# Rotary half-swap moved from partition-shifted ScalarE copies to GpSimd-issued SBUF DMAs, with new staging buffers and a repacked scratch tile

A Trainium2 kernel in raw Bass, reviewed for correctness before it was run.

## The reference

~~~python
import jax, jax.numpy as jnp
from jax import lax
import numpy as np
D_MODEL = 1024
BATCH = 1
SEQ = 512
DEPTH = 2
CHUNK = 64
D_MIX = D_MODEL
HEAD_DIM = 64
N_Q_HEADS = 8
N_KV_HEADS = 2
GQA_GROUP = N_Q_HEADS // N_KV_HEADS
D_ATTN = N_Q_HEADS * HEAD_DIM
D_KV = N_KV_HEADS * HEAD_DIM
WINDOW = 128
WINDOW_CHUNKS = WINDOW // CHUNK
ROPE_THETA = 10000.0
D_LRU = D_MIX - D_ATTN
LRU_BLOCKS = 8
LRU_BLOCK_DIM = D_LRU // LRU_BLOCKS
LRU_CONV_WIDTH = 4
LRU_C = 8.0
D_IN_PROJ = D_ATTN + 2 * D_KV + 2 * D_LRU
D_FF = 3 * D_MODEL
FFN_CONV_WIDTH = 3
N_MOD = 6
NORM_EPS = 1e-6
MASK_VALUE = -1e30
kernel_name = "hybrid_swa_sink_rglru_convffn_sandwich_adaln"
def rms_norm(x, g):
    x32 = x.astype(jnp.float32)
    y = x32 * lax.rsqrt(jnp.mean(x32 * x32, axis=-1, keepdims=True) + NORM_EPS)
    return (y * g.astype(jnp.float32)).astype(x.dtype)
def causal_dwconv(x, w, b):
    k_width = w.shape[0]
    seq = x.shape[1]
    xp = jnp.pad(x, ((0, 0), (k_width - 1, 0), (0, 0)))
    y = b
    for j in range(k_width):
        y = y + w[j] * xp[:, j:j + seq]
    return y
def rope_tables(positions):
    inv_freq = ROPE_THETA ** (-jnp.arange(0, HEAD_DIM, 2, dtype=jnp.float32) / HEAD_DIM)
    ang = positions.astype(jnp.float32)[..., None] * inv_freq
    return jnp.cos(ang)[:, :, None, :], jnp.sin(ang)[:, :, None, :]
def apply_rope(t, cos, sin):
    t32 = t.astype(jnp.float32)
    t1, t2 = t32[..., :HEAD_DIM // 2], t32[..., HEAD_DIM // 2:]
    return jnp.concatenate([t1 * cos - t2 * sin, t2 * cos + t1 * sin], axis=-1).astype(t.dtype)
def band_chunks(t):
    n_chunks = t.shape[1]
    parts = []
    for j in range(WINDOW_CHUNKS - 1, -1, -1):
        parts.append(jnp.pad(t, ((0, 0), (j, 0), (0, 0), (0, 0), (0, 0)))[:, :n_chunks])
    return jnp.concatenate(parts, axis=2)
def sliding_window_attention(q, k, v, sinks):
    bsz, seq = q.shape[0], q.shape[1]
    n_chunks = seq // CHUNK
    qc = q.reshape(bsz, n_chunks, CHUNK, N_KV_HEADS, GQA_GROUP, HEAD_DIM)
    kb = band_chunks(k.reshape(bsz, n_chunks, CHUNK, N_KV_HEADS, HEAD_DIM))
    vb = band_chunks(v.reshape(bsz, n_chunks, CHUNK, N_KV_HEADS, HEAD_DIM))
    scores = jnp.einsum('bnqhgd,bnkhd->bnhgqk', qc, kb,
                        preferred_element_type=jnp.float32) * (HEAD_DIM ** -0.5)
    chunk_ids = jnp.arange(n_chunks)[:, None]
    key_back = (WINDOW_CHUNKS - 1) - jnp.arange(WINDOW_CHUNKS * CHUNK) // CHUNK
    valid = (chunk_ids - key_back[None, :]) >= 0
    scores = jnp.where(valid[None, :, None, None, None, :], scores, MASK_VALUE)
    sink = jnp.broadcast_to(sinks.astype(jnp.float32).reshape(1, 1, N_KV_HEADS, GQA_GROUP, 1, 1),
                            scores.shape[:-1] + (1,))
    probs = jax.nn.softmax(jnp.concatenate([scores, sink], axis=-1), axis=-1)[..., :-1]
    out = jnp.einsum('bnhgqk,bnkhd->bnqhgd', probs.astype(v.dtype), vb)
    return out.reshape(bsz, seq, D_ATTN)
def rg_lru(x, w_a, b_a, w_x, b_x, lam):
    bsz, seq = x.shape[0], x.shape[1]
    xb = x.reshape(bsz, seq, LRU_BLOCKS, LRU_BLOCK_DIM)
    r = jax.nn.sigmoid((jnp.einsum('bsnd,nde->bsne', xb, w_a).reshape(bsz, seq, D_LRU) + b_a).astype(jnp.float32))
    i = jax.nn.sigmoid((jnp.einsum('bsnd,nde->bsne', xb, w_x).reshape(bsz, seq, D_LRU) + b_x).astype(jnp.float32))
    log_a = -LRU_C * r * jax.nn.softplus(-lam.astype(jnp.float32))
    a = jnp.exp(log_a)
    b = jnp.sqrt(-jnp.expm1(2.0 * log_a)) * (i * x.astype(jnp.float32))
    def combine(left, right):
        a_l, b_l = left
        a_r, b_r = right
        return a_l * a_r, a_r * b_l + b_r
    _, h = lax.associative_scan(combine, (a, b), axis=1)
    return h.astype(x.dtype)
def hybrid_mixer(h, cos, sin, w_in, sinks, conv_w, conv_b, w_a, b_a, w_x, b_x, lam,
                 g_attn, g_lru, w_out):
    bsz, seq = h.shape[0], h.shape[1]
    proj = h @ w_in
    q, k, v, x_lru, gate = jnp.split(
        proj, [D_ATTN, D_ATTN + D_KV, D_ATTN + 2 * D_KV, D_ATTN + 2 * D_KV + D_LRU], axis=-1)
    q = apply_rope(q.reshape(bsz, seq, N_Q_HEADS, HEAD_DIM), cos, sin)
    k = apply_rope(k.reshape(bsz, seq, N_KV_HEADS, HEAD_DIM), cos, sin)
    v = v.reshape(bsz, seq, N_KV_HEADS, HEAD_DIM)
    attn_out = sliding_window_attention(q, k, v, sinks)
    lru_out = rg_lru(causal_dwconv(x_lru, conv_w, conv_b), w_a, b_a, w_x, b_x, lam) \
        * jax.nn.gelu(gate, approximate=True)
    merged = jnp.concatenate([rms_norm(attn_out, g_attn), rms_norm(lru_out, g_lru)], axis=-1)
    return merged @ w_out
def conv_ffn(h, w_up, conv_w, conv_b, w_down):
    u = causal_dwconv(h @ w_up, conv_w, conv_b)
    g, val = jnp.split(u, 2, axis=-1)
    return (jax.nn.gelu(g, approximate=True) * val) @ w_down
def setup_inputs(seed: int = 0) -> dict:
    key = jax.random.key(seed)
    ks = jax.random.split(key, 26)
    def nrm(k, shape, scale):
        return jax.random.normal(k, shape, jnp.float32) * scale
    def gain(k, shape):
        return 1.0 + 0.02 * jax.random.normal(k, shape, jnp.float32)
    x = nrm(ks[0], (BATCH, SEQ, D_MODEL), 1.0)
    c = nrm(ks[1], (BATCH, D_MODEL), 1.0)
    offset = jax.random.randint(ks[2], (BATCH, 1), 0, 8192, dtype=jnp.int32)
    positions = (offset + jnp.arange(SEQ, dtype=jnp.int32)[None, :]).astype(jnp.int32)
    a8 = jax.random.uniform(ks[15], (DEPTH, D_LRU), jnp.float32, minval=0.9, maxval=0.999)
    a0 = a8 ** (1.0 / LRU_C)
    lru_lambda = jnp.log(a0) - jnp.log1p(-a0)
    return {
        "x": x,
        "c": c,
        "positions": positions,
        "ada_w": nrm(ks[3], (DEPTH, D_MODEL, N_MOD * D_MODEL), 0.5 * D_MODEL ** -0.5),
        "ada_b": nrm(ks[4], (DEPTH, N_MOD * D_MODEL), 0.02),
        "mix_pre_g": gain(ks[5], (DEPTH, D_MODEL)),
        "mix_post_g": gain(ks[6], (DEPTH, D_MODEL)),
        "w_in": nrm(ks[7], (DEPTH, D_MODEL, D_IN_PROJ), D_MODEL ** -0.5),
        "attn_sinks": nrm(ks[8], (DEPTH, N_Q_HEADS), 0.5),
        "lru_conv_w": nrm(ks[9], (DEPTH, LRU_CONV_WIDTH, D_LRU), LRU_CONV_WIDTH ** -0.5),
        "lru_conv_b": nrm(ks[10], (DEPTH, D_LRU), 0.01),
        "lru_w_a": nrm(ks[11], (DEPTH, LRU_BLOCKS, LRU_BLOCK_DIM, LRU_BLOCK_DIM), LRU_BLOCK_DIM ** -0.5),
        "lru_b_a": nrm(ks[12], (DEPTH, D_LRU), 0.01),
        "lru_w_x": nrm(ks[13], (DEPTH, LRU_BLOCKS, LRU_BLOCK_DIM, LRU_BLOCK_DIM), LRU_BLOCK_DIM ** -0.5),
        "lru_b_x": nrm(ks[14], (DEPTH, D_LRU), 0.01),
        "lru_lambda": lru_lambda,
        "grp_g_attn": gain(ks[16], (DEPTH, D_ATTN)),
        "grp_g_lru": gain(ks[17], (DEPTH, D_LRU)),
        "w_out": nrm(ks[18], (DEPTH, D_MIX, D_MODEL), D_MIX ** -0.5),
        "ffn_pre_g": gain(ks[19], (DEPTH, D_MODEL)),
        "ffn_post_g": gain(ks[20], (DEPTH, D_MODEL)),
        "ffn_w_up": nrm(ks[21], (DEPTH, D_MODEL, 2 * D_FF), D_MODEL ** -0.5),
        "ffn_conv_w": nrm(ks[22], (DEPTH, FFN_CONV_WIDTH, 2 * D_FF), FFN_CONV_WIDTH ** -0.5),
        "ffn_conv_b": nrm(ks[23], (DEPTH, 2 * D_FF), 0.01),
        "ffn_w_down": nrm(ks[24], (DEPTH, D_FF, D_MODEL), D_FF ** -0.5),
    }
def reference(x, c, positions, ada_w, ada_b, mix_pre_g, mix_post_g, w_in, attn_sinks,
              lru_conv_w, lru_conv_b, lru_w_a, lru_b_a, lru_w_x, lru_b_x, lru_lambda,
              grp_g_attn, grp_g_lru, w_out, ffn_pre_g, ffn_post_g, ffn_w_up, ffn_conv_w,
              ffn_conv_b, ffn_w_down):
    cos, sin = rope_tables(positions)
    c_act = jax.nn.silu(c)
    bsz = c.shape[0]
    for l in range(DEPTH):
        mod = (c_act @ ada_w[l] + ada_b[l]).reshape(bsz, N_MOD, D_MODEL)[:, :, None, :]
        shift_m, scale_m, gate_m = mod[:, 0], mod[:, 1], mod[:, 2]
        shift_f, scale_f, gate_f = mod[:, 3], mod[:, 4], mod[:, 5]
        h = rms_norm(x, mix_pre_g[l]) * (1.0 + scale_m) + shift_m
        y = hybrid_mixer(h, cos, sin, w_in[l], attn_sinks[l], lru_conv_w[l], lru_conv_b[l],
                         lru_w_a[l], lru_b_a[l], lru_w_x[l], lru_b_x[l], lru_lambda[l],
                         grp_g_attn[l], grp_g_lru[l], w_out[l])
        x = x + gate_m * rms_norm(y, mix_post_g[l])
        h = rms_norm(x, ffn_pre_g[l]) * (1.0 + scale_f) + shift_f
        y = conv_ffn(h, ffn_w_up[l], ffn_conv_w[l], ffn_conv_b[l], ffn_w_down[l])
        x = x + gate_f * rms_norm(y, ffn_post_g[l])
    return x
_drawn_inputs = setup_inputs
def setup_inputs(seed=0):
    import zlib
    import numpy as np
    out = dict(_drawn_inputs(seed))
    spreads = {}
    factors = {'mix_pre_g': 6.397,
     'mix_post_g': 6.074,
     'attn_sinks': 8.0,
     'lru_conv_b': 8.0,
     'lru_b_a': 8.0,
     'lru_b_x': 8.0,
     'grp_g_attn': 8.0,
     'grp_g_lru': 8.0,
     'ffn_pre_g': 5.375,
     'ffn_post_g': 7.154,
     'ffn_conv_b': 8.0}
    for name, (base, spread) in spreads.items():
        noise = np.random.default_rng([zlib.crc32(name.encode()), seed]).standard_normal(out[name].shape)
        drawn = base * np.exp(spread * noise) if base else spread * noise
        out[name] = __import__('jax').numpy.asarray(drawn.astype(out[name].dtype))
    for name, factor in factors.items():
        out[name] = (out[name] * factor).astype(out[name].dtype)
    return out
~~~

## The kernel before

This version passed the check below.

Parts that the change does not touch are left out, as marked.

~~~python
import numpy as np
import concourse.bass as bass
from concourse import mybir
from contextlib import ExitStack
P = 128
DEPTH, SEQ, D = 2, 512, 1024
CHUNK, HD, NQ, NKV = 64, 64, 8, 2
D_ATTN, D_LRU = 512, 512
DFF = 3072
EPS = 1e-6
MASK = -1e30
THETA = 10000.0
KT = D // P
AT, LT = D_ATTN // P, D_LRU // P
QT = SEQ // P
PAIRS = DFF // P
GROUPS = PAIRS // KT
PROJ = ["k"] + ["q"] * AT + ["v"] + ["x"] * LT + ["g"] * LT
NPROJ = len(PROJ)
NOUT = KT
GSTEP = 3 * KT
NCH = NPROJ + NOUT + GROUPS * GSTEP
NMOD = 6
CONVW = 4
FCONV = 3
HEADS = [j + half * AT for j in range(AT) for half in range(2)]
COLS = {}
# ... lines 28 to 34 left out
NPAR = _at
TWO_PI = 6.283185307179586
# ... lines 37 to 47 left out
PI_PARTS = _parts(TWO_PI, 11, 3)
ROUND_MAGIC = float(1.5 * 2 ** 23)
COARSE = 1024.0
# ... lines 51 to 57 left out
GRP = 6
SLOTS_W = 6
PE_SHIFT = (1, 3, 5, 7)
SLAB = GRP * P
HALF = SEQ // 2
BACK = 2
def build(nc, A):
    fp32, fp32r, i32 = mybir.dt.float32, mybir.dt.float32r, mybir.dt.int32
    ALU, ACT, AX = mybir.AluOpType, mybir.ActivationFunctionType, mybir.AxisListType
    ctx = ExitStack()
    with ctx:
# ... lines 69 to 78 left out
        def sem(name):
            return ctx.enter_context(nc.semaphore(name))
# ... lines 81 to 84 left out
        I = sb("I", [P, 4, SEQ])
# ... lines 86 to 90 left out
        hH = sb("hH", [P, KT, SEQ], fp32r)
        hL = sb("hL", [P, KT, SEQ], fp32r)
        side_raw = [at(f"side{i}", [P, KT * P], top[0] - (2 - i) * KT * SEQ * 4 + 4 * SEQ * 4) for i in range(2)]
        raw_at = top[0]
        raw = sb("raw", [P, SLOTS_W * KT * P])
        wL = at("wL", [P, SLOTS_W * KT * P], raw_at, fp32r)
        wH = sb("wH", [P, SLOTS_W * KT * P], fp32r)
        csb = sb("csb", [P, D])
        par = sb("par", [P, DEPTH, NPAR])
        mod = sb("mod", [P, DEPTH * NMOD, KT])
        fac = sb("fac", [P, DEPTH, 4, KT])
        gw = sb("gw", [P, 2 * LT, P])
        ones = sb("ones", [P, P])
        ident = sb("ident", [P, P])
        R = sb("R", [P, 4, SEQ])
        kd = sb("kd", [P, CHUNK + SEQ])
        vw = sb("vw", [P, 8, P])
        scr = sb("scr", [P, 2 * SEQ])
        work = sb("work", [P, 2 * SEQ])
        cosT = sb("cosT", [P, SEQ])
        sinT = sb("sinT", [P, SEQ])
        sq = sb("sq", [P, SEQ])
        ssqv = sb("ssqv", [P, CHUNK + SEQ])
        ssq = ssqv[:, 0:SEQ]
        tiny = sb("tiny", [P, 132])
        spl = sb("spl", [P, DEPTH, LT])
        nspl = sb("nspl", [P, DEPTH, LT])
        sp1 = sb("sp1", [P, DEPTH, LT])
        sp2 = sb("sp2", [P, DEPTH, LT])
        sp3 = sb("sp3", [P, DEPTH, LT])
        assert top[0] <= nc.sbuf_usable_end, top[0]
        ps = ctx.enter_context(nc.psum_tensor("ps", [P, 8 * SEQ], fp32))
        def bank(b, n=1):
            return ps[:, b * SEQ:(b + n) * SEQ]
        def xt(j):
            return x[:, j * SEQ:(j + 1) * SEQ]
        def yt(j):
            return y[:, j * SEQ:(j + 1) * SEQ]
        def rt(j):
            return R[:, j % 4, :]
        vwf = vw[:, :, :].rearrange("p a b -> p (a b)")
        vT = ssqv[:, :]
        Rf = R[:, :, :].rearrange("p a b -> p (a b)")
        scores = [work[:, :], adaw[:, 0, :]]
        probsT = [scr[:, :], adaw[:, 1, :]]
        swaps = [scr[:, 0:SEQ], sq[:, :]]
        sqb = [sq[:, :], work[:, SEQ:2 * SEQ]]
        sum_of = [ssq, scr[:, 0:SEQ]]
        sum_full = scr[:, SEQ:2 * SEQ]
        xsq = [Rf[:, 0:4 * HALF], Rf[:, 4 * HALF:8 * HALF]]
        x4 = x[:, :].rearrange("p (j t) -> p j t", j=KT)
        y4 = y[:, :].rearrange("p (j t) -> p j t", j=KT)
        presq = [scr[:, :], vwf, work[:, :], gw[:, :, :].rearrange("p a b -> p (a b)")]
        ada_slots = [stage[:, 10, :], stage[:, 11, :], adaw[:, 0, :], adaw[:, 1, :], vwf]
        SIDE = [l * NCH + c for l in range(DEPTH)
                for c in (NPROJ + NOUT - 2, NPROJ + NOUT - 1, NCH - 2, NCH - 1)]
        RING = [n for n in range(DEPTH * NCH) if n not in SIDE]
# ... lines 148 to 170 left out
        def block_pair(n, kt):
            if n < GRP:
                at_ = slice(kt * SLAB + n * P, kt * SLAB + (n + 1) * P)
                return wH[:, at_], wL[:, at_]
            return high_of(n)[:, kt * P:(kt + 1) * P], low_of(n)[:, kt * P:(kt + 1) * P]
        def w_no(n):
            return n - GRP + 1
        def pcol(l, name, i=0):
            c = COLS[name] + i
            return par[:, l, c:c + 1]
        mx = [tiny[:, 0:8], tiny[:, 8:16]]
        den = [tiny[:, 16:24], tiny[:, 24:32]]
        es = [tiny[:, 32:40], tiny[:, 40:48]]
        eps = tiny[:, 56:57]
        sign = tiny[:, 57:58]
        freq = tiny[:, 58:59]
        sd8 = tiny[:, 48:56]
        rs8 = tiny[:, 88:96]
        csil = tiny[:, 64:72]
        craw = tiny[:, 72:80]
        ctmp = tiny[:, 80:88]
        gain1 = tiny[:, 96:104]
        ratio = tiny[:, 104:108]
        eps_a = tiny[:, 108:112]
        var4 = tiny[:, 112:116]
        sdp, rsp = tiny[:, 116:120], tiny[:, 120:124]
        sdx, rsx = tiny[:, 124:128], tiny[:, 128:132]
        edge = sb("edge", [P, GRP, BACK])
        nil = sb("nil", [P, P], fp32r)
        w_in = [sem(f"w_in{i}") for i in range(SLOTS_W)]
        side_in = [sem("side_in0"), sem("side_in1")]
        slab_in = [sem(f"slab_in{i}") for i in range(KT)]
        slab_hi, slab_lo, group_kt = sem("slab_hi"), sem("slab_lo"), sem("group_kt")
        w_hi, w_lo = sem("w_hi"), sem("w_lo")
        chunk_done, half_done = sem("chunk_done"), sem("half_done")
        stage_in = [sem(f"stage_in{i}") for i in range(2 * KT)]
        ada_in = [sem(f"ada_in{i}") for i in range(5)]
        ada_used = sem("ada_used")
        csil_ready, csil_mm, csb_ready = sem("csil_ready"), sem("csil_mm"), sem("csb_ready")
        shift_mm, shift_ready = sem("shift_mm"), sem("shift_ready")
        early_in, params_in, gw_in = sem("early_in"), sem("params_in"), sem("gw_in")
        x_in = [sem(f"x_in{i}") for i in range(4)]
        consts, nil_ready = sem("consts"), sem("nil_ready")
        dve_self, act_self = sem("dve_self"), sem("act_self")
        c_exp, sp_exp, sp_recip, sp_ready = sem("c_exp"), sem("sp_exp"), sem("sp_recip"), sem("sp_ready")
        presq_ready, presq_used, pool_self = sem("presq_ready"), sem("presq_used"), sem("pool_self")
        ang_ready, rope_ready = sem("ang_ready"), sem("rope_ready")
        ssq_ready, cols_ready, sd_ready = sem("ssq_ready"), sem("cols_ready"), sem("sd_ready")
        lru_summed = sem("lru_summed")
        rs_ready, rb_ready = sem("rs_ready"), sem("rb_ready")
        post_summed, post_cols, post_sd = sem("post_summed"), sem("post_cols"), sem("post_sd")
        post_rs, post_rb = sem("post_rs"), sem("post_rb")
        x_half, xsq_ready, x_summed = sem("x_half"), sem("xsq_ready"), sem("x_summed")
        x_cols, x_sd, x_rs, x_rb = sem("x_cols"), sem("x_sd"), sem("x_rs"), sem("x_rb")
        sq_ready, sq_used = sem("sq_ready"), sem("sq_used")
        tmp_ready, hi_ready, lo_ready = sem("tmp_ready"), sem("hi_ready"), sem("lo_ready")
        scan_done = sem("scan_done")
        var_ready, attn_hi, attn_lo = sem("var_ready"), sem("attn_hi"), sem("attn_lo")
        lru_tmp, lru_hi, lru_lo = sem("lru_tmp"), sem("lru_hi"), sem("lru_lo")
        x_base, taps_done, rope_done = sem("x_base"), sem("taps_done"), sem("rope_done")
        v_copied, g_copied = sem("v_copied"), sem("g_copied")
        swap_ready, v_pad = sem("swap_ready"), sem("v_pad")
        gate_mm, sig_done, aT_ready, b2_ready = sem("gate_mm"), sem("sig_done"), sem("aT_ready"), sem("b2_ready")
        root_ready, gated_ready, drive_ready = sem("root_ready"), sem("gated_ready"), sem("drive_ready")
        vw_mm, vw_ready = sem("vw_mm"), sem("vw_ready")
        s_mm, s_sub, s_exp, p_ready = sem("s_mm"), sem("s_sub"), sem("s_exp"), sem("p_ready")
        pt_mm, pt_copied, o_mm, o_copied, osq_ready = sem("pt_mm"), sem("pt_copied"), sem("o_mm"), sem("o_copied"), sem("osq_ready")
        gelu_ready, l_ready, lsq_ready = sem("gelu_ready"), sem("l_ready"), sem("lsq_ready")
        out_copied = sem("out_copied")
        p_base, p_taps, p_gelu, p_mul = sem("p_base"), sem("p_taps"), sem("p_gelu"), sem("p_mul")
        pair_hi, dn_half = sem("pair_hi"), sem("dn_half")
        f_base, f_taps, f_gelu, f_mul = sem("f_base"), sem("f_taps"), sem("f_gelu"), sem("f_mul")
        act_hi, act_lo, dn_read = sem("act_hi"), sem("act_lo"), sem("dn_read")
        stored = sem("stored")
        block = ctx.enter_context(nc.Block())
        ADDS = [6, 5]
        def halves_before(l, stage):
            return l * 13 + [0, 3, 7, 10][stage]
        IN_, OUT_, UP_, DOWN_ = range(4)
        def pair_done(l, stage, h, i):
            if h == 0:
                return half_done, halves_before(l, stage) + i + 1
            first = [0, NPROJ, FFN0, NCH - GRP][stage]
            return chunk_done, l * NCH + first + 2 * i + 2
        def pair_bank(h, i):
            return bank([[0, 1, 2, 6], [3, 4, 5, 7]][h][i])
        def part_of(h):
            return slice(h * HALF, (h + 1) * HALF)
        STAT_BANK = [0, 4]
        POST_BANK = [1, 7]
        X_BANK = [6, 7]
# ... lines 262 to 267 left out
        def lru_no(l, j):
            return l * LT + j + 1
        def rope_no(l, h, i):
            return l * GRP + h * (GRP // 2) + i + 1
        def in_bank(i):
            return 6 + i % 2
        GATE_BANKS = (2, 3)
        O_BANK = 4
        VALUE_BANK = [2, 3]
# ... lines 277 to 282 left out
        FIRST_X = PROJ.index("x")
        FIRST_G = NPROJ - LT
# ... lines 285 to 289 left out
        UNITS = {}
# ... lines 291 to 294 left out
        for _g in range(GROUPS):
# ... lines 296 to 299 left out
            for _j in range(KT if _g < GROUPS - 1 else 0):
                UNITS[down_no(_g, _j)] = [_u, _u + 1]
                _u += 2
        assert _u == DEPTH * NMOD * KT, _u
        UNIT0 = 2 * KT - len(PE_SHIFT)
        IN_UNITS = range(2 * KT, 3 * KT)
        LATE_UNITS = range(3 * KT, DEPTH * NMOD * KT)
# ... lines 307 to 313 left out
        def _(sp):
# ... lines 315 to 351 left out
            for n in range(GRP + 4, 2 * GRP):
                refill(n)
            for l in range(DEPTH):
                for i in range(NCH):
                    if l == 0 and i < GRP:
# ... lines 357 to 385 left out
            for h in range(2):
                for q in range(2):
                    sp.wait_ge(x_half, 2 * (norm_half(DEPTH - 1, 1, h) - 1) + q + 1)
                    sp.dma_start(out4[:, 4 * q:4 * q + 4, part_of(h)],
                                 x4[:, 4 * q:4 * q + 4, part_of(h)]).then_inc(stored, 16)
            sp.wait_ge(stored, 16 * 4)
        @block.gpsimd
        def _(pool):
            made = 0
            def const(tile, value):
                nonlocal made
                nc.gpsimd.memset(tile, value).then_inc(consts, 1)
                made += 1
                pool.wait_ge(consts, made)
            const(ident[:, :], 0.0)
            const(ones[:, :], 1.0)
            const(eps, EPS)
            const(kd[:, 0:CHUNK], 0.0)
            for q4 in range(4):
                const(sign[32 * q4:32 * q4 + 32, :], -1.0 if q4 % 2 == 0 else 1.0)
            nc.gpsimd.affine_select(out=ident[:, :], in_=ident[:, :], compare_op=ALU.not_equal, fill=1.0,
                                    base=0, pattern=[[-1, P]], channel_multiplier=1).then_inc(consts, 1)
            GTT, GTS = nc.gpsimd.tensor_tensor, nc.gpsimd.tensor_scalar
            W = Tally(pool_self)
            def link(ins):
                W.mark(ins)
                pool.wait_ge(pool_self, W.n)
            pool.wait_ge(sp_recip, 1)
            lam = par[:, :, COLS["lam"]:COLS["lam"] + LT]
            s1, s2, s3 = sp1[:, :, :], sp2[:, :, :], sp3[:, :, :]
            link(GTT(s2, s2, s1, ALU.mult))
            link(GTT(s1, s2, s2, ALU.mult))
            link(GTS(s3, s1, 1.0 / 17, 1.0 / 15, ALU.mult, ALU.add))
            for k in range(13, 0, -2):
                link(GTT(s3, s3, s1, ALU.mult))
                link(GTS(s3, s3, 1.0 / k, 1.0, ALU.add, ALU.mult))
            link(GTT(s3, s3, s2, ALU.mult))
            link(GTS(s1, lam, -0.5, 0.0, ALU.mult, ALU.max))
            link(GTT(s3, s3, s1, ALU.add))
            link(GTS(spl[:, :, :], s3, 8.0, 0.0, ALU.mult, ALU.add))
            GTS(nspl[:, :, :], s3, -16.0, 0.0, ALU.mult, ALU.add).then_inc(sp_ready, 1)
        NCONST = 9
        @block.scalar
        def _(act):
            S = Tally(act_self)
            def self_wait():
                act.wait_ge(act_self, S.n)
            def split_step(n):
                if n is None or n >= DEPTH * NCH:
                    return
                act.wait_ge(*landed(n))
                nc.scalar.activation(high_of(n), raw_of(n), ACT.Copy).then_inc(w_hi, 1)
            def fetch_sqrt():
                nc.scalar.activation(tiny[:, 60:61], eps, ACT.Sqrt)
            def sd_step(m, src, dim, groups=1):
                act.wait_ge(cols_ready, m + 1)
                nc.scalar.activation(sd8[:, 0:groups * QT], src[:, 0:groups * QT], ACT.Sqrt, bias=eps,
                                     scale=1.0 / dim).then_inc(sd_ready, 1)
            def square(l, k, s, src):
                if s >= 2 or l or k:
                    act.wait_ge(sq_used, add_no(l, k, s) - 2)
                nc.scalar.activation(sqb[add_no(l, k, s) % 2], src, ACT.Square).then_inc(sq_ready, 1)
            def post_root(l, k, h):
                at_ = slice(2 * h, 2 * h + 2)
                if k == 0:
                    act.wait_ge(var_ready, 2 * l + h + 1)
# ... lines 452 to 460 left out
            def x_root(l, k, h):
                act.wait_ge(x_cols, norm_half(l, k, h))
                nc.scalar.activation(sdx[:, 2 * h:2 * h + 2], bank(STAT_BANK[h])[:, 2:4], ACT.Sqrt, bias=eps,
                                     scale=1.0 / D).then_inc(x_sd, 1)
            def hi_half(l, k, h, j):
# ... lines 466 to 471 left out
            act.wait_ge(consts, 2)
            nc.scalar.activation(nil[:, :], ones[:, :], ACT.Copy, scale=0.0).then_inc(nil_ready, 1)
            act.wait_ge(early_in, 48)
            nc.scalar.activation(ctmp, craw, ACT.Exp, scale=-1.0).then_inc(c_exp, 1)
# ... lines 476 to 479 left out
            act.wait_ge(csil_mm, 1)
            nc.scalar.activation(csb[:, :], bank(6, 2), ACT.Copy).then_inc(csb_ready, 1)
            act.wait_ge(params_in, 16)
            lam = par[:, :, COLS["lam"]:COLS["lam"] + LT]
# ... lines 484 to 496 left out
                                     scale=-2.0).then_inc(rope_ready, 1)
            for kt in range(KT):
                act.wait_ge(slab_in[kt], 16)
                nc.scalar.activation(slab_of(wH, kt), slab_of(raw, kt), ACT.Copy).then_inc(slab_hi, 1)
                if kt == 3:
                    rope_tables()
                act.wait_ge(shift_ready, kt + 1)
                act.wait_ge(tmp_ready, kt + 1)
                nc.scalar.activation(hH[:, kt, :], rt(kt), ACT.Identity, bias=mod[:, 0, kt:kt + 1],
                                     scale=1.0).then_inc(hi_ready, 1)
            split_step(GRP)
            def in_swaps(l, h, i):
                if i < 2:
                    cols = slice(0, 2 * HALF)
                else:
                    cols = slice(0, HALF)
                act.wait_ge(*pair_done(l, IN_, h, i))
                if rope_no(l, h, i) > 2:
                    act.wait_ge(rope_done, rope_no(l, h, i) - 2)
                if i == 2:
                    if h == 0:
                        act.wait_ge(v_pad, l + 1)
                    nc.scalar.activation(vT[:, CHUNK + h * HALF:CHUNK + (h + 1) * HALF],
                                         pair_bank(h, i)[:, HALF:2 * HALF], ACT.Copy).then_inc(v_copied, 1)
                for q4 in range(4):
                    o = q4 ^ 1
                    last = nc.scalar.activation(swaps[rope_no(l, h, i) % 2][32 * q4:32 * q4 + 32, cols],
                                                pair_bank(h, i)[32 * o:32 * o + 32, cols], ACT.Copy)
                last.then_inc(swap_ready, 1)
            for l in range(DEPTH):
                B = l * NCH
                par_l = par[:, l, :]
                def x_bias(j):
                    act.wait_ge(chunk_done, B + FIRST_X + j + 1)
                    nc.scalar.activation(xc[:, j, :], bank(in_bank(FIRST_X + j)), ACT.Identity, bias=pcol(l, "lcb", j),
                                         scale=pcol(l, "lcw", (CONVW - 1) * LT + j)).then_inc(x_base, 1)
                def gate_out(j):
                    act.wait_ge(chunk_done, B + FIRST_G + j + 1)
                    act.wait_ge(gated_ready, l * LT + j + 1)
                    if j < LT - 1:
                        nc.scalar.activation(xc[:, j, :], bank(in_bank(FIRST_G + j)), ACT.Copy).then_inc(g_copied, 1)
                    else:
                        nc.scalar.activation(xc[:, j, :], bank(in_bank(FIRST_G + j)),
                                             ACT.Gelu_apprx_tanh).then_inc(g_copied, 1)
                        fetch_sqrt()
                def gelus():
                    xcf = xc[:, 0:LT - 1, :].rearrange("p a b -> p (a b)")
                    act.wait_ge(g_copied, l * LT + LT - 1)
                    nc.scalar.activation(xcf, xcf, ACT.Gelu_apprx_tanh).then_inc(gelu_ready, 1)
                def copy_values(h):
                    act.wait_ge(vw_mm, 2 * l + h + 1)
                    nc.scalar.activation(vwf[:, h * SEQ:(h + 1) * SEQ], bank(VALUE_BANK[h]),
                                         ACT.Copy).then_inc(vw_ready, 1)
                def gate_sigmoids(j):
                    act.wait_ge(gate_mm, l * LT + j + 1)
# ... lines 552 to 569 left out
                def copy_pt(t):
                    act.wait_ge(pt_mm, l * QT + t + 1)
                    if t >= 2:
                        act.wait_ge(o_mm, l * QT + t - 1)
                    nc.scalar.activation(probsT[t % 2], bank(4, 2), ACT.Copy).then_inc(pt_copied, 1)
                def square_out(t):
                    act.wait_ge(o_mm, l * QT + t + 1)
# ... lines 577 to 579 left out
                def attn_high(t):
                    for j in range(AT):
                        last = nc.scalar.activation(mH[:, j, t * P:(t + 1) * P], bank(O_BANK)[:, j * P:(j + 1) * P],
                                                    ACT.Copy, scale=pcol(l, "g_attn", j))
                    last.then_inc(attn_hi, 1)
                def lru_square(j):
                    act.wait_ge(l_ready, l * LT + j + 1)
                    nc.scalar.activation(I[:, j, :], yt(AT + j), ACT.Square).then_inc(lsq_ready, 1)
                def lru_high(j):
                    act.wait_ge(lru_tmp, lru_no(l, j))
                    nc.scalar.activation(mH[:, AT + j, :], yt(AT + j), ACT.Copy).then_inc(lru_hi, 1)
                def out_evict(h, i):
                    act.wait_ge(*pair_done(l, OUT_, h, i))
                    if i == 0:
                        nc.scalar.activation(sum_of[h], pair_bank(h, i), ACT.Square)
                    else:
                        square(l, 0, 3 * h + i - 1, pair_bank(h, i))
                    nc.scalar.activation(y4[:, 2 * i:2 * i + 2, part_of(h)],
                                         pair_bank(h, i).rearrange("p (j t) -> p j t", j=2),
                                         ACT.Copy).then_inc(out_copied, 1)
                def pair_base(h, p):
                    act.wait_ge(*pair_done(l, UP_, h, p))
                    if p == 2:
                        act.wait_ge(p_mul, l * 6 + 3 * h + 1)
                    for c in (2 * p, 2 * p + 1):
                        col = p + (c % 2) * PAIRS
                        last = nc.scalar.activation(
                            R[:, c % 4, part_of(h)], pair_bank(h, p)[:, (c % 2) * HALF:(c % 2 + 1) * HALF],
                            ACT.Identity, bias=pcol(l, "fcb", col), scale=pcol(l, "fcw", 2 * 2 * PAIRS + col))
                    last.then_inc(p_base, 1)
# ... lines 610 to 613 left out
                def pair_high(h, p):
                    act.wait_ge(p_mul, l * 6 + 3 * h + p + 1)
                    last = nc.scalar.activation(mH[:, p, part_of(h)], I[:, 2 + p % 2, part_of(h)], ACT.Copy)
                    last.then_inc(act_hi if h else pair_hi, 1)
                O0 = B + NPROJ
# ... lines 619 to 783 left out
                pair_high(0, 2)
                if l + 1 < DEPTH:
                    act.dma_start(gw[:, :, :], A["gw"][l + 1]).then_inc(gw_in, 16)
                for p in range(3):
# ... lines 788 to 793 left out
                for g in range(GROUPS):
                    for c in range(GRP if g == 0 else 0, 2 * KT):
# ... lines 796 to 809 left out
                        if c % 2:
                            act.wait_ge(f_mul, f_no(l, u) // 2)
                            nc.scalar.activation(mH[:, p, :], I[:, 2 + p % 2, :], ACT.Copy).then_inc(act_hi, 1)
                        split_step(ring_next(n, SLOTS_W - 1))
                    if g == GROUPS - 1:
# ... lines 815 to 842 left out
                post_root(l, 1, 0)
                if l == DEPTH - 1:
                    for i in range(3):
                        down_squares(1, i)
# ... lines 847 to 885 left out
        def _(dve):
            V = Tally(dve_self)
            TT, TS, STT = nc.vector.tensor_tensor, nc.vector.tensor_scalar, nc.vector.scalar_tensor_tensor
# ... lines 889 to 893 left out
            def lo_chunk(n):
                if n is None or n >= DEPTH * NCH:
                    return
                dve.wait_ge(w_hi, w_no(n))
# ... lines 898 to 927 left out
            def post_variance(l, h):
                dve.wait_ge(post_cols, norm_half(l, 0, h))
                at_ = slice(2 * h, 2 * h + 2)
                STT(out=var4[:, at_], in0=bank(STAT_BANK[h])[:, 0:2], scalar=1.0 / D, in1=eps_a[:, at_],
                    op0=ALU.mult, op1=ALU.add).then_inc(var_ready, 1)
            def post_recip(l, k, h):
                dve.wait_ge(post_sd, norm_half(l, k, h))
                at_ = slice(2 * h, 2 * h + 2)
                nc.vector.reciprocal(rsp[:, at_], sdp[:, at_]).then_inc(post_rs, 1)
            def x_update(l, k, h, q):
# ... lines 938 to 940 left out
                for j in range(4 * q, 4 * q + 4):
                    V.mark(STT(out=yt(j)[:, part_of(h)], in0=yt(j)[:, part_of(h)], scalar=fac[:, l, 2 * k + 1, j:j + 1],
                               in1=bank(POST_BANK[h])[:, 0:HALF], op0=ALU.mult, op1=ALU.mult))
                self_wait()
                xs, ys = x4[:, 4 * q:4 * q + 4, part_of(h)], y4[:, 4 * q:4 * q + 4, part_of(h)]
                TT(xs, xs, ys, ALU.add).then_inc(x_half, 1)
            def x_fold(l, k, h, q):
                dve.wait_ge(xsq_ready, 2 * (norm_half(l, k, h) - 1) + q + 1)
                TT(xsq[q][:, 0:2 * HALF], xsq[q][:, 0:2 * HALF], xsq[q][:, 2 * HALF:], ALU.add).then_inc(x_summed, 1)
            def x_recip(l, k, h):
                dve.wait_ge(x_sd, norm_half(l, k, h))
                at_ = slice(2 * h, 2 * h + 2)
                nc.vector.reciprocal(rsx[:, at_], sdx[:, at_]).then_inc(x_rs, 1)
            def tmp_half(l, k, h, j):
                gains = fac[:, l, 2, :] if k == 0 else fac[:, l + 1, 0, :]
                dve.wait_ge(x_rb, norm_half(l, k, h))
                dve.wait_ge(x_half, 2 * (norm_half(l, k, h) - 1) + j // 4 + 1)
                STT(out=yt(j)[:, part_of(h)], in0=xt(j)[:, part_of(h)], scalar=gains[:, j:j + 1],
                    in1=bank(X_BANK[h])[:, 0:HALF], op0=ALU.mult, op1=ALU.mult).then_inc(tmp_ready, 1)
            def lo_half(l, k, h, j):
                bias = mod[:, l * NMOD + 3, :] if k == 0 else mod[:, (l + 1) * NMOD, :]
# ... lines 962 to 989 left out
            for kt in range(KT):
# ... lines 991 to 1010 left out
                    sums = bank(7)[:, 8 + kt:9 + kt]
                else:
                    dve.wait_ge(ada_used, used)
                    sums = mod[:, 0, kt:kt + 1]
                TT(mod[:, 0, kt:kt + 1], sums, bias_col(0, kt, 1), ALU.add).then_inc(shift_ready, 1)
                dve.wait_ge(slab_hi, kt + 1)
                TT(slab_of(wL, kt), slab_of(raw, kt), slab_of(wH, kt).bitcast(fp32), ALU.subtract).then_inc(slab_lo, 1)
                dve.wait_ge(shift_ready, kt + 1)
                dve.wait_ge(hi_ready, kt + 1)
                STT(out=hL[:, kt, :], in0=rt(kt), scalar=mod[:, 0, kt:kt + 1], in1=hi_of(hL)[:, kt, :],
                    op0=ALU.add, op1=ALU.subtract).then_inc(lo_ready, 1)
                if kt == 2:
                    PI = 3.1415925
                    reduce_angle(1.0)
                    TS(ang, ang, PI, -PI, ALU.min, ALU.max).then_inc(ang_ready, 1)
            lo_chunk(GRP)
            def rope(l, h, i):
                wide = 2 if i < 2 else 1
                cols = slice(0, wide * HALF)
                r = rope_no(l, h, i)
                t1 = [scr[:, SEQ:SEQ + wide * HALF], R[:, 3, 0:wide * HALF]][r % 2]
                t2 = swaps[r % 2][:, cols]
                turn = lambda table: table[:, part_of(h)].unsqueeze(1).broadcast_to([P, wide, HALF])
                both = lambda t: t.rearrange("p (j t) -> p j t", j=wide)
                dve.wait_ge(swap_ready, r)
                V.mark(TT(both(t1), both(pair_bank(h, i)[:, cols]), turn(cosT), ALU.mult))
                link(TT(both(t2), both(t2), turn(sinT), ALU.mult))
                if i == 0:
                    TT(kd[:, CHUNK + h * HALF:CHUNK + (h + 1) * HALF], t1[:, 0:HALF], t2[:, 0:HALF], ALU.add)
                    TT(yt(0)[:, part_of(h)], t1[:, HALF:], t2[:, HALF:], ALU.add).then_inc(rope_done, 1)
                else:
                    first = 2 * i - 1
                    TT(y4[:, first:first + wide, part_of(h)], both(t1), both(t2), ALU.add).then_inc(rope_done, 1)
            for l in range(DEPTH):
                B = l * NCH
                par_l = par[:, l, :]
                def units(i):
                    if l == 0:
                        for u in UNITS.get(i, []):
                            mod_unit(u)
                def late(k, n):
                    if l == 0:
                        for u in range(3 * KT + k, 3 * KT + k + n):
                            mod_unit(u)
                def softmax(t):
                    sc = scores[t % 2].rearrange("p (s k) -> p s k", s=NQ)
                    m8, e8 = mx[t % 2], es[t % 2]
                    bc = lambda v: v.unsqueeze(2).broadcast_to([P, NQ, P])
                    sink = par_l[:, COLS["sink"]:COLS["sink"] + NQ]
# ... lines 1060 to 1123 left out
                def attn_low(t):
                    dve.wait_ge(attn_hi, l * QT + t + 1)
                    at_ = slice(t * P, (t + 1) * P)
                    for j in range(AT):
                        last = STT(out=mL[:, j, at_], in0=bank(O_BANK)[:, j * P:(j + 1) * P], scalar=pcol(l, "g_attn", j),
# ... lines 1129 to 1131 left out
                if l == 0:
                    dve.wait_ge(rope_ready, 1)
                    nc.vector.memset(vT[:, 0:CHUNK], 0.0).then_inc(v_pad, 1)
                    mod_unit(IN_UNITS[0])
                    rope(0, 0, 0)
# ... lines 1137 to 1287 left out
                def pair_taps(h, p):
                    dve.wait_ge(p_base, l * 6 + 3 * h + p + 1)
                    at_ = h * HALF
                    for back in (1, BACK):
                        for c in (2 * p, 2 * p + 1):
                            col = p + (c % 2) * PAIRS
                            w = pcol(l, "fcw", (2 - back) * 2 * PAIRS + col)
                            buf, acc = R[:, c % 4, :], pair_bank(h, p)[:, (c % 2) * HALF:(c % 2 + 1) * HALF]
                            if h:
                                V.mark(STT(out=buf[:, at_:at_ + back], in0=edge[:, c, BACK - back:BACK], scalar=w,
                                           in1=buf[:, at_:at_ + back], op0=ALU.mult, op1=ALU.add))
                            ins = STT(out=buf[:, at_ + back:at_ + HALF], in0=acc[:, 0:HALF - back], scalar=w,
                                      in1=buf[:, at_ + back:at_ + HALF], op0=ALU.mult, op1=ALU.add)
                            if back == 1:
                                V.mark(ins)
                        if back == 1:
                            if h == 0:
                                accs = pair_bank(h, p).rearrange("p (c t) -> p c t", c=2)
                                nc.vector.tensor_copy(edge[:, 2 * p:2 * p + 2, :], accs[:, :, HALF - BACK:HALF])
                            self_wait()
                    ins.then_inc(p_taps, 1)
# ... lines 1309 to 1445 left out
                N0 = B + NCH
                last_l = l == DEPTH - 1
                def down_full(j):
                    dve.wait_ge(chunk_done, D0 + j + 1)
                    TT(yt(j), bank(4 + j % 2), yt(j), ALU.add).then_inc(dn_read, 1)
                def down_half(h, i):
                    dve.wait_ge(*pair_done(l, DOWN_, h, i))
                    ys = y4[:, 2 + 2 * i:4 + 2 * i, part_of(h)]
                    TT(ys, pair_bank(h, i).rearrange("p (j t) -> p j t", j=2), ys, ALU.add).then_inc(dn_half, 1)
                def fold_full(h):
                    link(TT(sum_of[h][:, 0:HALF], sum_of[h][:, 0:HALF], sum_full[:, part_of(h)], ALU.add))
                    dve.sem_inc(post_summed, 1)
                down_full(0)
# ... lines 1459 to 1526 left out
                x_recip(l, 1, 1)
                nc.vector.memset(vT[:, 0:CHUNK], 0.0).then_inc(v_pad, 1)
                tmp_half(l, 1, 1, 0)
                tmp_half(l, 1, 1, 1)
# ... lines 1531 to 1553 left out
        def _(pe):
# ... lines 1555 to 1574 left out
            def open_bank(h, i):
                mm(pair_bank(h, i), nil[:, :], nil[:, 0:1].broadcast_to([P, SEQ]), True, False)
            def half_products(acc, n, h, hi_, lo_, kts, opens, closes, ready=None):
                for kt in kts:
# ... lines 1579 to 1593 left out
            def pair_acc(h, i, c):
                return pair_bank(h, i)[:, (c % 2) * HALF:(c % 2 + 1) * HALF]
            def finish(last, h, c):
                if h:
# ... lines 1598 to 1656 left out
            def norm_cols(m, lru=None):
                out = bank(6) if lru is not None else bank(7)
                def cols(g, src):
                    for t in range(QT):
                        last = mm(out[:, g * QT + t:g * QT + t + 1], src[:, t * P:(t + 1) * P], ones[:, 0:1], True, True)
# ... lines 1662 to 1665 left out
                pe.wait_ge(ssq_ready, m + 1)
                cols(0, ssq).then_inc(cols_ready, 1)
            def half_sums(h, at_, src):
                for t in range(2):
# ... lines 1670 to 1693 left out
            def x_spread(l, k, h):
                pe.wait_ge(x_rs, norm_half(l, k, h))
                half_spread(X_BANK[h], h, rsx).then_inc(x_rb, 1)
            def norm_spread(m, b, rs=rs8):
                pe.wait_ge(rs_ready, m + 1)
# ... lines 1699 to 1724 left out
            for l in range(DEPTH):
                B = l * NCH
# ... lines 1727 to 1736 left out
                def values(h):
                    pe.wait_ge(v_copied, 2 * l + h + 1)
                    pe.wait_ge(rope_done, rope_no(l, h, 2) if h == 0 else rope_no(l, h, 0))
                    for w in range(4):
                        first = (4 * h + w) * CHUNK
# ... lines 1742 to 1744 left out
                def scores_mm(t):
                    pe.wait_ge(rope_done, rope_no(l, t // 2, 2))
                    if t:
                        pe.wait_ge(s_sub, l * QT + t)
# ... lines 1749 to 1946 left out
def kernel(**inputs):
# ... lines 1948 to 1950 left out
    L = DEPTH
# ... lines 1952 to 1991 left out
    par = np.empty((L, P, NPAR), np.float32)
    def put(name, cols):
        par[:, :, COLS[name]:COLS[name] + cols.shape[-1]] = cols
    for name, key in [("mix_pre", "mix_pre_g"), ("mix_post", "mix_post_g"), ("ffn_pre", "ffn_pre_g"),
# ... lines 1996 to 2005 left out
    arrays = {
# ... lines 2007 to 2010 left out
        "in_inv_freq": np.tile(inv, P // half).reshape(P, 1),
    }
    nc = bacc.Bacc("TRN2", target_bir_lowering=False, num_devices=1)
    A = {}
    for name, arr in arrays.items():
        A[name[3:]] = nc.dram_tensor(name, arr.shape, mybir.dt.from_np(arr.dtype), kind="ExternalInput").ap()
    A["out"] = nc.dram_tensor("out_0", (P, KT * SEQ), mybir.dt.float32, kind="ExternalOutput").ap()
# ... lines 2018 to 2022 left out
~~~

## The change

The change takes the 32-partition swap that RoPE needs off ScalarE. ScalarE now makes one full-height copy of each projected pair from PSUM into a double-buffered `rraw`. Four DMAs issued by the otherwise idle GpSimd queue then move the 32-partition blocks into `swaps`, and VectorE waits for all four before it rotates. Room for `rraw` is helped by shrinking `tiny` and placing `rsx` over columns of `gain1`.

~~~diff
--- before.py
+++ after.py
@@ -111,9 +111,9 @@
         sinT = sb("sinT", [P, SEQ])
         sq = sb("sq", [P, SEQ])
         ssqv = sb("ssqv", [P, CHUNK + SEQ])
         ssq = ssqv[:, 0:SEQ]
-        tiny = sb("tiny", [P, 132])
+        tiny = sb("tiny", [P, 128])
         spl = sb("spl", [P, DEPTH, LT])
         nspl = sb("nspl", [P, DEPTH, LT])
         sp1 = sb("sp1", [P, DEPTH, LT])
         sp2 = sb("sp2", [P, DEPTH, LT])
@@ -193,10 +193,11 @@
         ratio = tiny[:, 104:108]
         eps_a = tiny[:, 108:112]
         var4 = tiny[:, 112:116]
         sdp, rsp = tiny[:, 116:120], tiny[:, 120:124]
-        sdx, rsx = tiny[:, 124:128], tiny[:, 128:132]
+        sdx, rsx = tiny[:, 124:128], tiny[:, 96:100]
         edge = sb("edge", [P, GRP, BACK])
+        rraw = [sb("rraw0", [P, SEQ])[:, :], sb("rraw1", [P, SEQ])[:, :]]
         nil = sb("nil", [P, P], fp32r)
         w_in = [sem(f"w_in{i}") for i in range(SLOTS_W)]
         side_in = [sem("side_in0"), sem("side_in1")]
         slab_in = [sem(f"slab_in{i}") for i in range(KT)]
@@ -228,9 +229,9 @@
         var_ready, attn_hi, attn_lo = sem("var_ready"), sem("attn_hi"), sem("attn_lo")
         lru_tmp, lru_hi, lru_lo = sem("lru_tmp"), sem("lru_hi"), sem("lru_lo")
         x_base, taps_done, rope_done = sem("x_base"), sem("taps_done"), sem("rope_done")
         v_copied, g_copied = sem("v_copied"), sem("g_copied")
-        swap_ready, v_pad = sem("swap_ready"), sem("v_pad")
+        raw_copied, swap_ready, v_pad = sem("raw_copied"), sem("swap_ready"), sem("v_pad")
         gate_mm, sig_done, aT_ready, b2_ready = sem("gate_mm"), sem("sig_done"), sem("aT_ready"), sem("b2_ready")
         root_ready, gated_ready, drive_ready = sem("root_ready"), sem("gated_ready"), sem("drive_ready")
         vw_mm, vw_ready = sem("vw_mm"), sem("vw_ready")
         s_mm, s_sub, s_exp, p_ready = sem("s_mm"), sem("s_sub"), sem("s_exp"), sem("p_ready")
@@ -423,8 +424,20 @@
             link(GTS(s1, lam, -0.5, 0.0, ALU.mult, ALU.max))
             link(GTT(s3, s3, s1, ALU.add))
             link(GTS(spl[:, :, :], s3, 8.0, 0.0, ALU.mult, ALU.add))
             GTS(nspl[:, :, :], s3, -16.0, 0.0, ALU.mult, ALU.add).then_inc(sp_ready, 1)
+            def rope_swaps(l, h, i):
+                r = rope_no(l, h, i)
+                cols = slice(0, (2 if i < 2 else 1) * HALF)
+                pool.wait_ge(raw_copied, r)
+                for q4 in range(4):
+                    o = q4 ^ 1
+                    nc.gpsimd.dma_start(swaps[r % 2][32 * q4:32 * q4 + 32, cols],
+                                        rraw[r % 2][32 * o:32 * o + 32, cols]).then_inc(swap_ready, 16)
+            for l in range(DEPTH):
+                for h in range(2):
+                    for i in range(GRP // 2):
+                        rope_swaps(l, h, i)
         NCONST = 9
         @block.scalar
         def _(act):
             S = Tally(act_self)
@@ -517,13 +530,10 @@
                     if h == 0:
                         act.wait_ge(v_pad, l + 1)
                     nc.scalar.activation(vT[:, CHUNK + h * HALF:CHUNK + (h + 1) * HALF],
                                          pair_bank(h, i)[:, HALF:2 * HALF], ACT.Copy).then_inc(v_copied, 1)
-                for q4 in range(4):
-                    o = q4 ^ 1
-                    last = nc.scalar.activation(swaps[rope_no(l, h, i) % 2][32 * q4:32 * q4 + 32, cols],
-                                                pair_bank(h, i)[32 * o:32 * o + 32, cols], ACT.Copy)
-                last.then_inc(swap_ready, 1)
+                nc.scalar.activation(rraw[rope_no(l, h, i) % 2][:, cols], pair_bank(h, i)[:, cols],
+                                     ACT.Copy).then_inc(raw_copied, 1)
             for l in range(DEPTH):
                 B = l * NCH
                 par_l = par[:, l, :]
                 def x_bias(j):
@@ -1031,9 +1041,9 @@
                 t1 = [scr[:, SEQ:SEQ + wide * HALF], R[:, 3, 0:wide * HALF]][r % 2]
                 t2 = swaps[r % 2][:, cols]
                 turn = lambda table: table[:, part_of(h)].unsqueeze(1).broadcast_to([P, wide, HALF])
                 both = lambda t: t.rearrange("p (j t) -> p j t", j=wide)
-                dve.wait_ge(swap_ready, r)
+                dve.wait_ge(swap_ready, 64 * r)
                 V.mark(TT(both(t1), both(pair_bank(h, i)[:, cols]), turn(cosT), ALU.mult))
                 link(TT(both(t2), both(t2), turn(sinT), ALU.mult))
                 if i == 0:
                     TT(kd[:, CHUNK + h * HALF:CHUNK + (h + 1) * HALF], t1[:, 0:HALF], t2[:, 0:HALF], ALU.add)
~~~

## The check

The check is the build for the chip, then a run in the instruction-level simulator with its race detector on. The run must end, and the outputs must be finite and agree with the reference within bounds. The ways it can end:

A. it passes
B. a data race: two accesses to the same memory (SBUF, PSUM or DRAM) that nothing orders, a PSUM bank conflict among them
C. a semaphore race: a wait that different increments can meet, or an increment or clear that is not ordered with a wait and can change what the wait sees
D. deadlock or hang: instructions wait on each other for ever, whether the build finds the cycle, the simulator stops, or the run times out
E. NaN or inf turns up in an output or on the way
F. wrong values: finite, but they differ from the reference by more than the check allows
G. a read of memory that was never written or still holds another tile's data, or an access out of bounds
H. the build refuses the kernel: no space, an operand or instruction that the hardware rules do not allow, or a check of the builder such as low-precision accumulation
I. the chip stops the program with an error

## The review, before the run

**`swap_ready`, the place that deserves the least trust.** It was a compute semaphore: ScalarE raised it by 1 per rope, in order. Now four DMAs per rope each do `.then_inc(swap_ready, 16)`, and VectorE waits `dve.wait_ge(swap_ready, 64 * r)`. The totals match: 4 × 16 = 64 per rope and 12 ropes, so the last wait is 768 of 768.

The question is which increments can make up 64·r. GpSimd waits only `pool.wait_ge(raw_copied, r)` before it issues the four DMAs of rope r, and it never waits for the earlier ones to land. ScalarE holds back only with `rope_done, rope_no(l, h, i) - 2`, and only when r > 2. So ScalarE may fill `rraw[1]` for r=1 and `rraw[0]` for r=2 without VectorE having started rope 1.

Eight DMAs can then be in flight on one semaphore. By the totals alone: Three complete DMAs of r=1 plus one of r=2 give 48 + 16 = 64. The wait for rope 1 can pass while part of `swaps[1]` (`sq`) is still stale. Partial counts across the DMA engines allow this. The same overlap exists for every neighbouring pair r, r+1.

The Trainium skill's page on DMA says that sharing a queue does not order completions, and that two in-flight DMAs on one semaphore can fill each other's count. It asks for one semaphore per in-flight slot. The rest of the kernel keeps to that with `slab_in[kt]`, `x_in[i]`, `ada_in[i]` and `side_in[2]`, or waits for the full total, as with `early_in` at 48 and `stored` at 64. No line closes this case. Two semaphores indexed by `r % 2` would, because `rope_done` already orders r against r+2.

**`rraw`.** ScalarE writes it, the DMAs read it after `raw_copied`, and it is reused at r+2 behind `rope_done >= r`. That is sound provided the 64·r wait really means the DMAs of r finished.

**`swaps` (`scr[:, 0:SEQ]`, `sq`).** Everything that had to precede ScalarE's old write still precedes `raw_copied`, so it also precedes the DMA. Later users already had to follow VectorE's in-place `link(TT(both(t2), ...))`, which now follows the DMA. This is safe apart from the ambiguous count.

**PSUM pair banks.** ScalarE's read ends before `raw_copied`, and VectorE's read of `pair_bank` comes after `swap_ready`. The two reads of a bank remain apart. The `vT` copy for i=2 is earlier in ScalarE order.

**Swap mapping.** Destination block q4 takes source block q4^1, as before. Columns are 2·HALF for i<2 and HALF for i=2 on both the copy and the DMA. All operands are fp32 and each copy keeps 32 partitions, so there is no cast or shape fault.

**`rsx` over `gain1`.** Columns 96:100 lie inside 96:104. A `gain1` write between `x_recip` and PE's `x_spread` would corrupt a scale. `tmp_half` waits `x_rb`, which puts PE's read before later VectorE work. The uses of `gain1` are in lines not shown, so a small doubt stays.

**Space.** `rraw` adds 4096 bytes per partition and `tiny` gives back 32. The visible assert sits before `edge`, `rraw` and `nil`, so it does not cover them. The trim suggests a tight fit worked out on purpose. One more semaphore leaves roughly 145 in use, below the 256 on the core, of which some are reserved.

**Deadlock.** GpSimd first waits `sp_recip`, which should come from start-up work ahead of the ropes. After that the chain ScalarE → GpSimd → VectorE → `rope_done` has slack of two. No cycle is visible.

**Numerics and initialisation.** ScalarE's copy plus a byte move gives the same values as before. Every byte the DMA reads was written by the copy of the same r.

Chances: A 13%, B 9%, C 65%, D 2%, E 1%, F 2%, G 1%, H 6%, I 1%.

Forecast: C

## The result

The version failed with a semaphore race.

~~~text
SemaphoreRace: DVE (I-2366) waits for semaphore $206 swap_ready >= 64, which can be met by Pool (I-721) (incremented it to 16), Pool (I-722) (incremented it to 32), Pool (I-723) (incremented it to 48), Pool (I-724) (incremented it to 64) and also by Pool (I-726) (incremented it to 80), Pool (I-727) (incremented it to 96), Pool (I-728) (incremented it to 112), Pool (I-729) (incremented it to 128): on hardware the wait may pass after either.
~~~

## The repair

A later version passed the same check. Against the failing version:

~~~diff
--- before.py
+++ after.py
@@ -224,19 +224,19 @@
         x_half, xsq_ready, x_summed = sem("x_half"), sem("xsq_ready"), sem("x_summed")
         x_cols, x_sd, x_rs, x_rb = sem("x_cols"), sem("x_sd"), sem("x_rs"), sem("x_rb")
         sq_ready, sq_used = sem("sq_ready"), sem("sq_used")
         tmp_ready, hi_ready, lo_ready = sem("tmp_ready"), sem("hi_ready"), sem("lo_ready")
         scan_done = sem("scan_done")
         var_ready, attn_hi, attn_lo = sem("var_ready"), sem("attn_hi"), sem("attn_lo")
         lru_tmp, lru_hi, lru_lo = sem("lru_tmp"), sem("lru_hi"), sem("lru_lo")
         x_base, taps_done, rope_done = sem("x_base"), sem("taps_done"), sem("rope_done")
         v_copied, g_copied = sem("v_copied"), sem("g_copied")
-        raw_copied, swap_ready, v_pad = sem("raw_copied"), sem("swap_ready"), sem("v_pad")
+        raw_copied, swap_ready, v_pad = sem("raw_copied"), [sem("swap_even"), sem("swap_odd")], sem("v_pad")
         gate_mm, sig_done, aT_ready, b2_ready = sem("gate_mm"), sem("sig_done"), sem("aT_ready"), sem("b2_ready")
         root_ready, gated_ready, drive_ready = sem("root_ready"), sem("gated_ready"), sem("drive_ready")
         vw_mm, vw_ready = sem("vw_mm"), sem("vw_ready")
         s_mm, s_sub, s_exp, p_ready = sem("s_mm"), sem("s_sub"), sem("s_exp"), sem("p_ready")
         pt_mm, pt_copied, o_mm, o_copied, osq_ready = sem("pt_mm"), sem("pt_copied"), sem("o_mm"), sem("o_copied"), sem("osq_ready")
         gelu_ready, l_ready, lsq_ready = sem("gelu_ready"), sem("l_ready"), sem("lsq_ready")
         out_copied = sem("out_copied")
         p_base, p_taps, p_gelu, p_mul = sem("p_base"), sem("p_taps"), sem("p_gelu"), sem("p_mul")
         pair_hi, dn_half = sem("pair_hi"), sem("dn_half")
@@ -426,19 +426,19 @@
             link(GTS(spl[:, :, :], s3, 8.0, 0.0, ALU.mult, ALU.add))
             GTS(nspl[:, :, :], s3, -16.0, 0.0, ALU.mult, ALU.add).then_inc(sp_ready, 1)
             def rope_swaps(l, h, i):
                 r = rope_no(l, h, i)
                 cols = slice(0, (2 if i < 2 else 1) * HALF)
                 pool.wait_ge(raw_copied, r)
                 for q4 in range(4):
                     o = q4 ^ 1
                     nc.gpsimd.dma_start(swaps[r % 2][32 * q4:32 * q4 + 32, cols],
-                                        rraw[r % 2][32 * o:32 * o + 32, cols]).then_inc(swap_ready, 16)
+                                        rraw[r % 2][32 * o:32 * o + 32, cols]).then_inc(swap_ready[r % 2], 16)
             for l in range(DEPTH):
                 for h in range(2):
                     for i in range(GRP // 2):
                         rope_swaps(l, h, i)
         NCONST = 9
         @block.scalar
         def _(act):
             S = Tally(act_self)
             def self_wait():
@@ -1036,19 +1036,19 @@
             lo_chunk(GRP)
             def rope(l, h, i):
                 wide = 2 if i < 2 else 1
                 cols = slice(0, wide * HALF)
                 r = rope_no(l, h, i)
                 t1 = [scr[:, SEQ:SEQ + wide * HALF], R[:, 3, 0:wide * HALF]][r % 2]
                 t2 = swaps[r % 2][:, cols]
                 turn = lambda table: table[:, part_of(h)].unsqueeze(1).broadcast_to([P, wide, HALF])
                 both = lambda t: t.rearrange("p (j t) -> p j t", j=wide)
-                dve.wait_ge(swap_ready, 64 * r)
+                dve.wait_ge(swap_ready[r % 2], 64 * ((r + 1) // 2))
                 V.mark(TT(both(t1), both(pair_bank(h, i)[:, cols]), turn(cosT), ALU.mult))
                 link(TT(both(t2), both(t2), turn(sinT), ALU.mult))
                 if i == 0:
                     TT(kd[:, CHUNK + h * HALF:CHUNK + (h + 1) * HALF], t1[:, 0:HALF], t2[:, 0:HALF], ALU.add)
                     TT(yt(0)[:, part_of(h)], t1[:, HALF:], t2[:, HALF:], ALU.add).then_inc(rope_done, 1)
                 else:
                     first = 2 * i - 1
                     TT(y4[:, first:first + wide, part_of(h)], both(t1), both(t2), ALU.add).then_inc(rope_done, 1)
             for l in range(DEPTH):
~~~

## Why

**The fault.** GpSimd issues four DMAs per rope, each ending in `.then_inc(swap_ready, 16)`. VectorE waits with `dve.wait_ge(swap_ready, 64 * r)`. One semaphore therefore counts the completions of two ropes that can be in flight together.

**Counting out the message.** `rope_no` is `l * GRP + h * (GRP // 2) + i + 1`, so the first call, (0, 0, 0), has r = 1 and waits for 64. No other r gives 64, so the named wait belongs to that call. GpSimd's loop issues four DMAs for r = 1, then waits for `raw_copied` to reach 2, then issues four for r = 2. In that order the totals are 16, 32, 48, 64 and then 80, 96, 112, 128. These are the two sets in the message, I-721 to I-724 and I-726 to I-729.

**Why nothing separates the two sets.**
- ScalarE's guard is `if rope_no(l, h, i) > 2:` followed by `act.wait_ge(rope_done, rope_no(l, h, i) - 2)`. For r = 1 and r = 2 it does not wait at all. For later ropes it holds r back only until r − 2 is done.
- In `rope_swaps` GpSimd waits for `raw_copied` alone, with no wait of its own for its earlier DMAs or for VectorE.
- So the DMAs of r = 2 can be issued before VectorE has passed its wait for r = 1.

The totals in the message assume that the increments land in issue order, which nothing enforces across the DMA engines. Partial counts across the DMA engines can make up 64 from increments of both ropes. The wait then passes with part of `swaps[1]`, which is `sq`, not yet delivered.

Before the change, ScalarE raised the semaphore by 1 per rope, in order, from its own instruction. A value of r then meant that ropes 1 to r were ready. The new code kept the running total, although the increments now came from DMAs, and those of r = 1 and r = 2 have no mutual order.

**The repair.** Three lines remove the fault:
- `swap_ready` becomes `[sem("swap_even"), sem("swap_odd")]`;
- the DMAs raise `swap_ready[r % 2]`;
- VectorE waits `dve.wait_ge(swap_ready[r % 2], 64 * ((r + 1) // 2))`.

The counts fit: r = 1 waits for 64 on the odd semaphore, r = 2 for 64 on the even one, r = 3 for 128 on the odd one.

The next rope on the same semaphore is r + 2. Its DMAs follow its `raw_copied`. That follows ScalarE's wait for `rope_done` ≥ r, which VectorE raises only after its wait for r has passed. So no increment of r + 2 can help meet the wait for r. The increments of one rope's four DMAs may still land in any order, because the wait needs all of them.

This is a cure and not a way to quiet the check. The ordering at distance two was already in the code, and the repair makes the semaphore match it.

**What the repair leaves alone.** The `rraw` buffers, the shorter `tiny`, `rsx` laid over columns 96:100, the `raw_copied` handshake and the swap mapping are unchanged in the version that passed.

**Not settled.** The message names one race, at r = 1. Which later neighbours can also overlap is not shown. Whether this interleaving gave wrong numbers in any run is not shown either.

## On a chip

Yes, it can do harm: VectorE can rotate with stale partitions of `swaps`, and a late DMA can land on top of the in-place product in `t2`. The Trainium skill's page "DMA: Bandwidth & Descriptors" reports the same pattern on trn2, with stale partitions when two DMAs in flight shared a semaphore. For this kernel it is an inference from the code and the tool's message, and was not run on a chip.

## The review in hindsight

The review named the fault and the letter. The deciding step was to set the wait against what can be in flight: ScalarE's guard reaches back two ropes and GpSimd waits only for `raw_copied`, so "Three complete DMAs of r=1 plus one of r=2 give 48 + 16 = 64". It did not stop at the matching total of 768. Its proposed cure, two semaphores indexed by `r % 2`, is the repair that passed, and its reason, that `rope_done` already orders r against r+2, is why that works.

One sentence goes too far: "The same overlap exists for every neighbouring pair r, r+1." Ropes 6 and 7 lie on either side of the layer boundary. `scores_mm` waits for `rope_done` up to `rope_no(l, t // 2, 2)`, which is 6 for the second half of layer 0, and rope 7 needs projections of layer 1. The calls are left out, but those printed lines point to that pair being ordered by the data flow. The forecast did not depend on it.

## What to carry to other kernels

When a copy on a compute engine becomes a DMA, check its semaphore again: a running total that was sound with in-order increments can be met by a later DMA's completions. For each wait, ask which increments may already be in flight when it is reached, and not only whether the totals agree. If a buffer that DMAs fill has two slots and the reuse guard reaches back two trips, give each slot its own semaphore and count only that slot's trips, and check that the guard puts the next trip's increments on it after the earlier trip's wait has passed.
